# Loading of the layer-0 output projection weights in pieces, the matching order of accumulation, and the semaphore counts around it

A Trainium2 kernel in raw Bass, reviewed for correctness before it was run.

## The reference

~~~python
import math
import jax, jax.numpy as jnp
from jax import lax
import numpy as np
D_MODEL = 1024
BATCH = 1
SEQ = 1024
DEPTH = 2
DEC_BATCH = 8
DEC_SEQ = 16
PAST_LEN = 1024
CHUNK = 64
N_EVEN = (DEPTH + 1) // 2
N_ODD = DEPTH // 2
EPS = 1e-6
CONV_W = 4
NEG_INF = -1e30
LRU_WIDTH = D_MODEL // 2
LRU_HEADS = 8
LRU_BLOCK = LRU_WIDTH // LRU_HEADS
LRU_C = 8.0
HEAD_DIM = 64
ATT_HEADS = (D_MODEL // 2) // HEAD_DIM
ATT_KV_HEADS = 2
ATT_GROUP = ATT_HEADS // ATT_KV_HEADS
WINDOW = 128
ROT_DIM = HEAD_DIM // 4
ROPE_THETA = 500000.0
ATT_WIDTH = ATT_HEADS * HEAD_DIM
KV_WIDTH = ATT_KV_HEADS * HEAD_DIM
EVEN_IN = 2 * LRU_WIDTH + ATT_WIDTH + 2 * KV_WIDTH + ATT_WIDTH
EVEN_MIX = LRU_WIDTH + ATT_WIDTH
EVEN_SPLITS = (LRU_WIDTH, 2 * LRU_WIDTH, 2 * LRU_WIDTH + ATT_WIDTH,
               2 * LRU_WIDTH + ATT_WIDTH + KV_WIDTH, 2 * LRU_WIDTH + ATT_WIDTH + 2 * KV_WIDTH)
GDN_DK = 128
GDN_DV = 128
GDN_HEADS = D_MODEL // GDN_DV
GDN_KW = GDN_HEADS * GDN_DK
GDN_VW = GDN_HEADS * GDN_DV
GDN_CONV_CH = 2 * GDN_KW + GDN_VW
ODD_IN = GDN_CONV_CH + GDN_VW + 2 * GDN_HEADS
ODD_SPLITS = (GDN_CONV_CH, GDN_CONV_CH + GDN_VW, GDN_CONV_CH + GDN_VW + GDN_HEADS)
kernel_name = "hybrid_streaming_encoder_step"
def rms_norm(x, g):
    xf = x.astype(jnp.float32)
    y = xf * lax.rsqrt(jnp.mean(xf * xf, axis=-1, keepdims=True) + EPS)
    return (y * g.astype(jnp.float32)).astype(x.dtype)
def l2_normalize(x):
    return x * lax.rsqrt(jnp.sum(x * x, axis=-1, keepdims=True) + EPS)
def modulate(c, mod_w, mod_b):
    mod = jnp.dot(jax.nn.silu(c), mod_w) + mod_b
    shift, scale, gate = jnp.split(mod, 3, axis=-1)
    return shift[:, None], scale[:, None], gate[:, None]
def causal_dwconv(u, buf, w):
    t = u.shape[1]
    ext = jnp.concatenate([buf.astype(u.dtype), u], axis=1)
    y = ext[:, 0:t] * w[0]
    for j in range(1, CONV_W):
        y = y + ext[:, j:j + t] * w[j]
    return y, ext[:, t:]
def partial_rope(x, pos):
    half = ROT_DIM // 2
    inv = ROPE_THETA ** (-(jnp.arange(half, dtype=jnp.float32) * 2.0 / ROT_DIM))
    ang = pos.astype(jnp.float32)[:, None] * inv[None, :]
    cos = jnp.cos(ang)[None, :, None, :]
    sin = jnp.sin(ang)[None, :, None, :]
    xf = x.astype(jnp.float32)
    x1 = xf[..., :half]
    x2 = xf[..., half:ROT_DIM]
    out = jnp.concatenate([x1 * cos - x2 * sin, x2 * cos + x1 * sin, xf[..., ROT_DIM:]], axis=-1)
    return out.astype(x.dtype)
def rg_lru(x, h0, w_a, b_a, w_x, b_x, lam):
    bsz, t, _ = x.shape
    xf = x.astype(jnp.float32)
    xb = xf.reshape(bsz, t, LRU_HEADS, LRU_BLOCK)
    r = jax.nn.sigmoid(jnp.einsum('bthi,hij->bthj', xb, w_a.astype(jnp.float32)).reshape(bsz, t, LRU_WIDTH) + b_a)
    i = jax.nn.sigmoid(jnp.einsum('bthi,hij->bthj', xb, w_x.astype(jnp.float32)).reshape(bsz, t, LRU_WIDTH) + b_x)
    log_a = -LRU_C * r * jax.nn.softplus(-lam.astype(jnp.float32))
    a = jnp.exp(log_a)
    gated_x = jnp.sqrt(-jnp.expm1(2.0 * log_a)) * (i * xf)
    def combine(lhs, rhs):
        a_l, b_l = lhs
        a_r, b_r = rhs
        return a_l * a_r, a_r * b_l + b_r
    a_cum, h_zero = lax.associative_scan(combine, (a, gated_x), axis=1)
    h = h_zero + a_cum * h0.astype(jnp.float32)[:, None]
    return h.astype(x.dtype), h[:, -1].astype(x.dtype)
def sink_window_attention(q, k, v, k_past, v_past, n_past_valid, sinks):
    bsz, t = q.shape[:2]
    cb = min(CHUNK, t)
    nb = t // cb
    m = WINDOW + cb
    k_ext = jnp.concatenate([k_past.astype(k.dtype), k], axis=1)
    v_ext = jnp.concatenate([v_past.astype(v.dtype), v], axis=1)
    idx = jnp.arange(nb)[:, None] * cb + jnp.arange(m)[None, :]
    kb = jnp.take(k_ext, idx, axis=1)
    vb = jnp.take(v_ext, idx, axis=1)
    qb = q.reshape(bsz, nb, cb, ATT_KV_HEADS, ATT_GROUP, HEAD_DIM)
    s = jnp.einsum('bnqhgd,bnmhd->bnhgqm', qb, kb,
                   preferred_element_type=jnp.float32) * (HEAD_DIM ** -0.5)
    valid = idx >= (WINDOW - n_past_valid)
    s = jnp.where(valid[None, :, None, None, None, :], s, NEG_INF)
    sink = sinks.astype(jnp.float32).reshape(ATT_KV_HEADS, ATT_GROUP)[None, None, :, :, None, None]
    mx = jnp.maximum(jnp.max(s, axis=-1, keepdims=True), sink)
    p = jnp.exp(s - mx)
    p = p / (jnp.sum(p, axis=-1, keepdims=True) + jnp.exp(sink - mx))
    o = jnp.einsum('bnhgqm,bnmhd->bnqhgd', p.astype(v.dtype), vb)
    return o.reshape(bsz, t, ATT_WIDTH)
def unit_lower_inverse(a, n):
    t = jnp.broadcast_to(jnp.eye(n, dtype=a.dtype), a.shape)
    p = -a
    n_steps = (n - 1).bit_length()
    for step in range(n_steps):
        t = t + jnp.matmul(t, p)
        if step + 1 < n_steps:
            p = jnp.matmul(p, p)
    return t
def gated_delta_rule(q, k, v, g, beta, s0):
    bsz, t, h, _ = q.shape
    dv = v.shape[-1]
    cb = min(CHUNK, t)
    nc = t // cb
    def chunks(a):
        a = a.reshape(bsz, nc, cb, h, -1)
        return jnp.transpose(a, (1, 0, 3, 2, 4))
    qc, kc, vc = chunks(q), chunks(k), chunks(v)
    gc = chunks(g[..., None])[..., 0]
    bc = chunks(beta[..., None])[..., 0]
    gcum = jnp.cumsum(gc, axis=-1)
    strict = jnp.tril(jnp.ones((cb, cb), dtype=bool), -1)
    incl = jnp.tril(jnp.ones((cb, cb), dtype=bool))
    diff = gcum[..., :, None] - gcum[..., None, :]
    decay_strict = jnp.where(strict, jnp.exp(jnp.where(strict, diff, 0.0)), 0.0)
    decay_incl = jnp.where(incl, jnp.exp(jnp.where(incl, diff, 0.0)), 0.0)
    k_beta = kc * bc[..., None]
    a_mat = jnp.einsum('nbhid,nbhjd->nbhij', k_beta, kc) * decay_strict
    t_mat = unit_lower_inverse(a_mat, cb)
    w = jnp.matmul(t_mat, k_beta * jnp.exp(gcum)[..., None])
    u = jnp.matmul(t_mat, vc * bc[..., None])
    qk = jnp.einsum('nbhid,nbhjd->nbhij', qc, kc) * decay_incl
    def step(state, inp):
        q_i, k_i, w_i, u_i, qk_i, g_i = inp
        v_new = u_i - jnp.einsum('bhck,bhkv->bhcv', w_i, state)
        o_i = (jnp.einsum('bhck,bhkv->bhcv', q_i * jnp.exp(g_i)[..., None], state)
               + jnp.einsum('bhcj,bhjv->bhcv', qk_i, v_new))
        g_last = g_i[..., -1:]
        k_dec = k_i * jnp.exp(g_last - g_i)[..., None]
        state = state * jnp.exp(g_last)[..., None] + jnp.einsum('bhck,bhcv->bhkv', k_dec, v_new)
        return state, o_i
    s_final, o = lax.scan(step, s0, (qc, kc, w, u, qk, gcum))
    o = jnp.transpose(o, (1, 0, 3, 2, 4)).reshape(bsz, t, h, dv)
    return o, s_final
def even_layer(x, c, conv_buf, h0, k_past, v_past, n_past_valid, pos0,
               mod_w, mod_b, norm_pre, norm_post, w_in, conv_w, conv_b,
               w_a, b_a, w_x, b_x, lam, sinks, w_out):
    bsz, t, _ = x.shape
    shift, scale, gate = modulate(c, mod_w, mod_b)
    hmod = rms_norm(x, norm_pre) * (1.0 + scale) + shift
    u = jnp.dot(hmod, w_in)
    x_a, g_a, q, k, v, g_b = jnp.split(u, EVEN_SPLITS, axis=-1)
    xc, new_buf = causal_dwconv(x_a, conv_buf, conv_w)
    h, h_last = rg_lru(xc + conv_b, h0, w_a, b_a, w_x, b_x, lam)
    y_a = h * jax.nn.silu(g_a)
    pos = pos0 + jnp.arange(t, dtype=jnp.int32)
    q = partial_rope(q.reshape(bsz, t, ATT_HEADS, HEAD_DIM), pos)
    k = partial_rope(k.reshape(bsz, t, ATT_KV_HEADS, HEAD_DIM), pos)
    v = v.reshape(bsz, t, ATT_KV_HEADS, HEAD_DIM)
    y_b = sink_window_attention(q, k, v, k_past, v_past, n_past_valid, sinks) * jax.nn.silu(g_b)
    y = jnp.dot(jnp.concatenate([y_a, y_b], axis=-1), w_out)
    x = x + gate * rms_norm(y, norm_post)
    return x, new_buf, h_last, k, v
def odd_layer(x, c, conv_buf, s0, mod_w, mod_b, norm_pre, norm_post, w_in,
              conv_w, a_log, dt_bias, head_norm, w_out):
    bsz, t, _ = x.shape
    shift, scale, gate = modulate(c, mod_w, mod_b)
    hmod = rms_norm(x, norm_pre) * (1.0 + scale) + shift
    u = jnp.dot(hmod, w_in)
    qkv, z, b, a = jnp.split(u, ODD_SPLITS, axis=-1)
    qkv_c, new_buf = causal_dwconv(qkv, conv_buf, conv_w)
    qkv_c = jax.nn.silu(qkv_c).astype(jnp.float32)
    q, k, v = jnp.split(qkv_c, (GDN_KW, 2 * GDN_KW), axis=-1)
    q = l2_normalize(q.reshape(bsz, t, GDN_HEADS, GDN_DK)) * (GDN_DK ** -0.5)
    k = l2_normalize(k.reshape(bsz, t, GDN_HEADS, GDN_DK))
    v = v.reshape(bsz, t, GDN_HEADS, GDN_DV)
    beta = jax.nn.sigmoid(b.astype(jnp.float32))
    g = -jnp.exp(a_log.astype(jnp.float32)) * jax.nn.softplus(a.astype(jnp.float32) + dt_bias)
    o, s_new = gated_delta_rule(q, k, v, g, beta, s0.astype(jnp.float32))
    o = rms_norm(o, head_norm) * jax.nn.silu(z.reshape(bsz, t, GDN_HEADS, GDN_DV).astype(jnp.float32))
    y = jnp.dot(o.reshape(bsz, t, GDN_VW).astype(x.dtype), w_out)
    x = x + gate * rms_norm(y, norm_post)
    return x, new_buf, s_new.astype(x.dtype)
def setup_inputs(seed: int = 0) -> dict:
    key = jax.random.key(seed)
    ks = iter(jax.random.split(key, 48))
    f32 = jnp.float32
    def nrm(shape, scale):
        return jax.random.normal(next(ks), shape, f32) * scale
    x_prompt = nrm((BATCH, SEQ, D_MODEL), 1.0)
    x_sample = nrm((DEC_BATCH, DEC_SEQ, D_MODEL), 1.0)
    state_lru_conv = nrm((N_EVEN, DEC_BATCH, CONV_W - 1, LRU_WIDTH), 1.0)
    state_lru_h = nrm((N_EVEN, DEC_BATCH, LRU_WIDTH), 0.5)
    cache_swa_k = nrm((N_EVEN, DEC_BATCH, WINDOW, ATT_KV_HEADS, HEAD_DIM), 1.0)
    cache_swa_v = nrm((N_EVEN, DEC_BATCH, WINDOW, ATT_KV_HEADS, HEAD_DIM), 1.0)
    state_gdn_conv = nrm((N_ODD, DEC_BATCH, CONV_W - 1, GDN_CONV_CH), 1.0)
    state_gdn_s = nrm((N_ODD, DEC_BATCH, GDN_HEADS, GDN_DK, GDN_DV), GDN_DK ** -0.5)
    c_prompt = nrm((BATCH, D_MODEL), 1.0)
    c_sample = nrm((DEC_BATCH, D_MODEL), 1.0)
    ev_mod_w = nrm((N_EVEN, D_MODEL, 3 * D_MODEL), 0.2 * D_MODEL ** -0.5)
    ev_mod_b = nrm((N_EVEN, 3 * D_MODEL), 0.02)
    ev_norm_pre = 1.0 + nrm((N_EVEN, D_MODEL), 0.02)
    ev_norm_post = 1.0 + nrm((N_EVEN, D_MODEL), 0.02)
    ev_w_in = nrm((N_EVEN, D_MODEL, EVEN_IN), D_MODEL ** -0.5)
    lru_conv_w = nrm((N_EVEN, CONV_W, LRU_WIDTH), CONV_W ** -0.5)
    lru_conv_b = nrm((N_EVEN, LRU_WIDTH), 0.02)
    lru_w_a = nrm((N_EVEN, LRU_HEADS, LRU_BLOCK, LRU_BLOCK), LRU_BLOCK ** -0.5)
    lru_b_a = nrm((N_EVEN, LRU_WIDTH), 0.02)
    lru_w_x = nrm((N_EVEN, LRU_HEADS, LRU_BLOCK, LRU_BLOCK), LRU_BLOCK ** -0.5)
    lru_b_x = nrm((N_EVEN, LRU_WIDTH), 0.02)
    u_lam = jax.random.uniform(next(ks), (N_EVEN, LRU_WIDTH), f32, 0.9, 0.999)
    lru_lambda = jnp.log(u_lam) - jnp.log1p(-u_lam)
    swa_sinks = nrm((N_EVEN, ATT_HEADS), 1.0)
    ev_w_out = nrm((N_EVEN, EVEN_MIX, D_MODEL), EVEN_MIX ** -0.5)
    od_mod_w = nrm((N_ODD, D_MODEL, 3 * D_MODEL), 0.2 * D_MODEL ** -0.5)
    od_mod_b = nrm((N_ODD, 3 * D_MODEL), 0.02)
    od_norm_pre = 1.0 + nrm((N_ODD, D_MODEL), 0.02)
    od_norm_post = 1.0 + nrm((N_ODD, D_MODEL), 0.02)
    od_w_in = nrm((N_ODD, D_MODEL, ODD_IN), D_MODEL ** -0.5)
    gdn_conv_w = nrm((N_ODD, CONV_W, GDN_CONV_CH), CONV_W ** -0.5)
    gdn_a_log = jnp.log(jax.random.uniform(next(ks), (N_ODD, GDN_HEADS), f32, 1.0, 16.0))
    dt = jnp.exp(jax.random.uniform(next(ks), (N_ODD, GDN_HEADS), f32, math.log(1e-3), math.log(1e-1)))
    gdn_dt_bias = dt + jnp.log(-jnp.expm1(-dt))
    gdn_head_norm = 1.0 + nrm((N_ODD, GDN_DV), 0.02)
    od_w_out = nrm((N_ODD, GDN_VW, D_MODEL), GDN_VW ** -0.5)
    return {
        'x_prompt': x_prompt, 'x_sample': x_sample,
        'state_lru_conv': state_lru_conv, 'state_lru_h': state_lru_h,
        'cache_swa_k': cache_swa_k, 'cache_swa_v': cache_swa_v,
        'state_gdn_conv': state_gdn_conv, 'state_gdn_s': state_gdn_s,
        'c_prompt': c_prompt, 'c_sample': c_sample,
        'ev_mod_w': ev_mod_w, 'ev_mod_b': ev_mod_b, 'ev_norm_pre': ev_norm_pre, 'ev_norm_post': ev_norm_post,
        'ev_w_in': ev_w_in, 'lru_conv_w': lru_conv_w, 'lru_conv_b': lru_conv_b,
        'lru_w_a': lru_w_a, 'lru_b_a': lru_b_a, 'lru_w_x': lru_w_x, 'lru_b_x': lru_b_x,
        'lru_lambda': lru_lambda, 'swa_sinks': swa_sinks, 'ev_w_out': ev_w_out,
        'od_mod_w': od_mod_w, 'od_mod_b': od_mod_b, 'od_norm_pre': od_norm_pre, 'od_norm_post': od_norm_post,
        'od_w_in': od_w_in, 'gdn_conv_w': gdn_conv_w, 'gdn_a_log': gdn_a_log, 'gdn_dt_bias': gdn_dt_bias,
        'gdn_head_norm': gdn_head_norm, 'od_w_out': od_w_out,
    }
def reference(x_prompt, x_sample, state_lru_conv, state_lru_h, cache_swa_k, cache_swa_v,
              state_gdn_conv, state_gdn_s, c_prompt, c_sample,
              ev_mod_w, ev_mod_b, ev_norm_pre, ev_norm_post, ev_w_in, lru_conv_w, lru_conv_b,
              lru_w_a, lru_b_a, lru_w_x, lru_b_x, lru_lambda, swa_sinks, ev_w_out,
              od_mod_w, od_mod_b, od_norm_pre, od_norm_post, od_w_in, gdn_conv_w, gdn_a_log,
              gdn_dt_bias, gdn_head_norm, od_w_out):
    xp, xs = x_prompt, x_sample
    bp = xp.shape[0]
    lru_conv_p, lru_conv_s, lru_h_p, lru_h_s = [], [], [], []
    swa_k_p, swa_k_s, swa_v_p, swa_v_s = [], [], [], []
    gdn_conv_p, gdn_conv_s, gdn_s_p, gdn_s_s = [], [], [], []
    for layer in range(DEPTH):
        if layer % 2 == 0:
            e = layer // 2
            ew = (ev_mod_w[e], ev_mod_b[e], ev_norm_pre[e], ev_norm_post[e], ev_w_in[e],
                  lru_conv_w[e], lru_conv_b[e], lru_w_a[e], lru_b_a[e], lru_w_x[e], lru_b_x[e],
                  lru_lambda[e], swa_sinks[e], ev_w_out[e])
            zero_buf = jnp.zeros((bp, CONV_W - 1, LRU_WIDTH), xp.dtype)
            zero_h = jnp.zeros((bp, LRU_WIDTH), xp.dtype)
            zero_kv = jnp.zeros((bp, WINDOW, ATT_KV_HEADS, HEAD_DIM), xp.dtype)
            xp, buf_p, h_p, k_p, v_p = even_layer(xp, c_prompt, zero_buf, zero_h, zero_kv, zero_kv, 0, 0, *ew)
            xs, buf_s, h_s, k_s, v_s = even_layer(xs, c_sample, state_lru_conv[e], state_lru_h[e],
                                                  cache_swa_k[e], cache_swa_v[e], WINDOW, PAST_LEN, *ew)
            lru_conv_p.append(buf_p)
            lru_conv_s.append(buf_s)
            lru_h_p.append(h_p)
            lru_h_s.append(h_s)
            swa_k_p.append(k_p[:, -WINDOW:])
            swa_v_p.append(v_p[:, -WINDOW:])
            swa_k_s.append(k_s)
            swa_v_s.append(v_s)
        else:
            o = layer // 2
            ow = (od_mod_w[o], od_mod_b[o], od_norm_pre[o], od_norm_post[o], od_w_in[o],
                  gdn_conv_w[o], gdn_a_log[o], gdn_dt_bias[o], gdn_head_norm[o], od_w_out[o])
            zero_buf = jnp.zeros((bp, CONV_W - 1, GDN_CONV_CH), xp.dtype)
            zero_s = jnp.zeros((bp, GDN_HEADS, GDN_DK, GDN_DV), jnp.float32)
            xp, buf_p, st_p = odd_layer(xp, c_prompt, zero_buf, zero_s, *ow)
            xs, buf_s, st_s = odd_layer(xs, c_sample, state_gdn_conv[o], state_gdn_s[o], *ow)
            gdn_conv_p.append(buf_p)
            gdn_conv_s.append(buf_s)
            gdn_s_p.append(st_p)
            gdn_s_s.append(st_s)
    return (xp, xs,
            jnp.stack(lru_conv_p), jnp.stack(lru_conv_s),
            jnp.stack(lru_h_p), jnp.stack(lru_h_s),
            jnp.stack(swa_k_p), jnp.stack(swa_k_s),
            jnp.stack(swa_v_p), jnp.stack(swa_v_s),
            jnp.stack(gdn_conv_p), jnp.stack(gdn_conv_s),
            jnp.stack(gdn_s_p), jnp.stack(gdn_s_s))
_drawn_inputs = setup_inputs
def setup_inputs(seed=0):
    import zlib
    import numpy as np
    out = dict(_drawn_inputs(seed))
    spreads = {}
    factors = {'ev_norm_pre': 2.755,
     'ev_norm_post': 8.0,
     'lru_b_a': 8.0,
     'lru_b_x': 7.57,
     'swa_sinks': 8.0,
     'od_norm_post': 8.0,
     'gdn_head_norm': 8.0}
    for name, (base, spread) in spreads.items():
        noise = np.random.default_rng([zlib.crc32(name.encode()), seed]).standard_normal(out[name].shape)
        drawn = base * np.exp(spread * noise) if base else spread * noise
        out[name] = __import__('jax').numpy.asarray(drawn.astype(out[name].dtype))
    for name, factor in factors.items():
        out[name] = (out[name] * factor).astype(out[name].dtype)
    return out
~~~

## The kernel before

This version passed the check below.

Parts that the change does not touch are left out, as marked.

~~~python
from contextlib import ExitStack
import numpy as np
import concourse.bass as bass
from concourse import mybir
F32 = mybir.dt.float32
ALU = mybir.AluOpType
ACT = mybir.ActivationFunctionType
AX = mybir.AxisListType
P = 128
D = 1024
KT = D // P
SEQ, NS, DS = 1024, 8, 16
NT = SEQ // P + 1
TOK = NT * P
NC = TOK // 3
LW = 512
LM = LW // P
H = 8
HD = 64
TAPS = 4
PRE = TAPS - 1
UW = PRE + SEQ + NS * (PRE + DS)
UC = UW - PRE
US = PRE + SEQ
EPS = 1e-6
LN4 = float(np.log(4.0))
NEG = -1e30
WIN = 128
def wait(eng, sem, value):
    eng.wait_ge(sem, value)
    if not isinstance(value, int):
        eng.sem_inc(PASSED[eng.engine], 1)
PASSED = {}
TURN_BANK = (6, 7, 5, 6)
BA_GROUPS = 6
BA_PARTS = ((2, 0, 0, NC), (2, 64, NC, 2 * NC), (3, 0, 2 * NC, 5 * NC // 2), (3, 64, 5 * NC // 2, TOK))
TURNED = {(4, 1): 0, (5, 0): 1, (5, 1): 2, (6, 0): 3, (6, 1): 4, (7, 0): 5, (7, 1): 6, (8, 1): 7}
NORMED = {3: (0, 1), 4: (2, 3), 5: (4, 5), 6: (6,), 7: (7,), 8: (8,)}
HELD = 4
GROUPS, GB = 12, 9
ORDER = (1, 0, 2, 3)
UPPER = 8
SAMPLE_DVE = {"kqs": 1, "r": 2, "vn": 3, "vm": 4, "o": 5, "state": 6}
SAMPLE_MM = {"kqs": 1, "turn": 2, "tr": 3, "o": 4, "kv": 5}
ACT_STEP = {"c_th": 1, "sp_ln": 2, "ba_ln": 3, "rows_ready": 4, "ca_exp": 5}
DVE_STEP = {"mod_zero0": 1, "sc_ready": 2, "l_const": 3, "mod_zero1": 4, "columns1": 5, "gl_ready": 6,
            "ca_arg": 7, "ca_ready": 8}
X_PIECES = ((0, 1), (1, 3), (3, 6), (6, 9))
SLOTS = ([3, 3, 2, 3, 2, 3, 2, 3] + [3, 3] + [3, 3]
         + [2, 2] + [2, 2, 2] * 2 + [2, 2, 3] * 3 + [2, 2, 2] + [2, 2, 4]
         + [4, 4, 4])
TAIL = len(SLOTS) - 4
def _spans():
    assert sum(SLOTS) == GROUPS * 8
    ends = [sum(SLOTS[:p + 1]) for p in range(len(SLOTS))]
    return list(zip([0] + ends, ends))
SPANS = _spans()
def products(p):
    for i in range(*SPANS[p]):
        if i < UPPER:
            yield 0, GROUPS * 8 - UPPER + i
        else:
            yield 1, i - UPPER
def ended(p):
    return [(dh, j // 8) for dh, j in products(p) if j % 8 == 7] if p >= 0 else []
EARLY = (0, 1, 2, 3, 8)
LATE = (4, 5, 6, 7)
FIRST = 3
def shares(p):
    if p >= FIRST:
        for i in range(2 * (p - FIRST), 2 * (p - FIRST) + 2):
            yield divmod(i, KT - 1)
assert 2 * (len(SLOTS) - FIRST) == 2 * len(EARLY) * (KT - 1)
SLOT_OF = {g: p for p in range(len(SLOTS)) for dh, g in ended(p) if dh}
TANH = {SLOT_OF[2] + TAPS + 1: 0, SLOT_OF[5] + TAPS + 1: 1, len(SLOTS) - 1: 2}
assert SLOT_OF[8] + TAPS <= len(SLOTS) - 1
class Count:
    def __init__(self, eng, sem):
        self.eng, self.sem, self.n = eng, sem, 0
        self.last = sem, 0
    def mark(self, ins):
        self.n += 1
        self.last = self.sem, self.n
        return ins.then_inc(self.sem, 1)
    def tell(self, ins, sem, value):
        self.last = sem, value
        return ins.then_inc(sem, 1)
    def sync(self):
        wait(self.eng, *self.last)
def tiles(n, body):
    for i in range(n):
        body(i)
def nine(body):
    for t in range(NT):
        body(t, t % 2, t // 2)
def past(t, n):
    return not isinstance(t, int) or t >= n
def bc(ap, axis, n):
    a = ap.unsqueeze(axis)
    shape = list(a.shape)
    shape[axis] = n
    return a.broadcast_to(shape)
def encoder(nc, I, O):
    ctx = ExitStack()
    with ctx:
        sem_made = {}
        def sem(name):
            if name not in sem_made:
                sem_made[name] = ctx.enter_context(nc.semaphore(name))
            return sem_made[name]
        ARENA = 53200
        mem = ctx.enter_context(nc.sbuf_tensor("mem", [P, ARENA], F32))
        psum = ctx.enter_context(nc.psum_tensor("psum", [P, 8, 512], F32))
        at = [0]
        def take(*shape):
            n = int(np.prod(shape))
            ap = mem[:, at[0]:at[0] + n]
            at[0] += n
            assert at[0] <= ARENA, at[0]
            if len(shape) > 1:
# ... lines 121 to 124 left out
        HT = take(KT, TOK)
        YT = take(KT, TOK)
# ... lines 127 to 134 left out
        X = take(NT, D)
# ... lines 136 to 138 left out
        wout_at = at[0]
        wout = take(KT, D)
        at[0] += 2 * D
        xh = take(2, D)
# ... lines 143 to 153 left out
        UA = take(LM, UW)
# ... lines 155 to 179 left out
        SS = take(8, 2 * WIN)
        PT = take(2, 4, P)
# ... lines 182 to 186 left out
        CV = take(3, UW)
# ... lines 188 to 192 left out
        RR, VN, QE, SP = take(P), take(P), take(P), take(P)
# ... lines 194 to 201 left out
        EE = take(NT, P)
        UM = take(NT - 1, P)
        kd_at = at[0]
        KD, VB, EQ, YF = take(NT, P), take(NT, P), take(NT, P), take(NT, P)
        XW = take(NT - 1, 64)
        SS1 = take(NS, P)
        VM = take(2, P)
        KQS = take(2, P)
# ... lines 210 to 214 left out
        CA = take(4, NT, H)
        EG = take(H, 16)
        MU = take(2, P)
        CW = take(3 * H, TAPS)
# ... lines 219 to 222 left out
        OO = VB
# ... lines 224 to 238 left out
        XT = take(2, D)
        assert at[0] <= kd_at
        PART = HT.rearrange("p k t -> p (k t)").rearrange("p (t d) -> p t d", d=D)
        x1_dram = nc.dram_tensor("x1_dram", (P, NT, D), F32, kind="Internal").ap()
        row_dram = nc.dram_tensor("row_dram", (H, TOK), F32, kind="Internal").ap()
        eg_dram = nc.dram_tensor("eg_dram", (H, 16), F32, kind="Internal").ap()
        block = ctx.enter_context(nc.Block())
        B = lambda b: psum[:, b, :]
        @block.sync
        def _(sp):
            PASSED[sp.engine] = sem("sp_passed")
            for ap, name in ((ident, "ident"), (cT, "cT"), (npre, "npre")):
                sp.dma_start(ap, I[name]).then_inc(sem("const_in"), 16)
            def mod_rows(l):
                sp.wait_ge(sem("dve_step"), DVE_STEP[f"mod_zero{l}"])
                sp.dma_start(modb[0:9], I["modb"][l:l + 1, :].broadcast_to([9, 3 * D])
                             ).then_inc(sem("modb_in"), 16)
                for g in range(4):
                    sp.dma_start(fold[32 * g:32 * g + 9], I["ident"][0:9, 0:9]
                                 ).then_inc(sem("modb_in"), 16)
                for g in range(4):
                    sp.dma_start(sel[32 * g:32 * g + 9], I["sel"]).then_inc(sem("modb_in"), 16)
                sp.dma_start(npost, I["npost"][l:l + 1, :].broadcast_to([P, D])
                             ).then_inc(sem("modb_in"), 16)
            def mod_loads(l, n):
                if n >= 2:
                    sp.wait_ge(sem("mod_mm"), 6 * l + n - 1)
                sp.dma_start(mw[l][:, n % 2], I["modw"][l, n]).then_inc(sem(f"mw_in{n % 2}"), 16)
            for q, (a, b) in enumerate(X_PIECES):
                sp.dma_start(X[:, a:b], I["x"][:, a:b]).then_inc(sem(f"x_in{q}"), 16)
            for n in range(2):
                mod_loads(0, n)
            mod_rows(0)
            for n in range(2, 4):
                mod_loads(0, n)
            for c in range(2):
                sp.dma_start(w0[:, c], I["w0"][c]).then_inc(sem(f"w0_in{c}"), 16)
            for n in range(4, 6):
                mod_loads(0, n)
            sp.dma_start(wqkv, I["wqkv"]).then_inc(sem("wqkv_in"), 16)
            for c in (2, 3):
                sp.wait_ge(sem("xa_mm"), 3 * (c - 1))
                sp.dma_start(w0[:, c % 2], I["w0"][c]).then_inc(sem(f"w0_in{c % 2}"), 16)
            sp.wait_ge(sem("xa_mm"), 9)
            sp.dma_start(w0[:, 0], I["w0"][4]).then_inc(sem("w0_in0"), 16)
            sp.wait_ge(sem("mod_done"), 1)
            sp.wait_ge(sem("n_tp"), NT)
            for ap, name in ((cw0, "cw0"), (gbias, "gbias"), (lam, "lam"), (h0, "h0")):
                sp.dma_start(ap, I[name]).then_inc(sem("lru_in"), 16)
            for m in range(LM):
                sp.dma_start(UA[:, m, US:].rearrange("p (s u) -> p s u", s=NS)[:, :, 0:PRE],
                             I["cs0"][:, m]).then_inc(sem("lru_in"), 16)
            for m in range(LM):
                if m:
                    sp.wait_ge(sem("l_mm"), 6 * m)
                sp.dma_start(gw, I["gw"][m]).then_inc(sem("gw_in"), 16)
                for q in range(2):
                    if m == 0 and q == 0:
                        continue
                    if m == 0:
                        sp.wait_ge(sem("xa_mm"), 12)
                    else:
                        sp.wait_ge(sem("g_mm"), 6 * m + 3 * q - 3)
                    sp.dma_start(w0[:, q], I["w0"][m * 2 + 4 + q]).then_inc(sem(f"w0_in{q}"), 16)
            sp.wait_ge(sem("xc_ready"), LM)
            sp.wait_ge(sem("hist0"), 2 * LM)
            sp.dma_start(amask, I["amask"]).then_inc(sem("att_in"), 16)
            sp.dma_start(rope, I["rope"]).then_inc(sem("att_in"), 16)
            sp.dma_start(kc, I["kc"]).then_inc(sem("att_in"), 16)
            sp.dma_start(vc, I["vc"]).then_inc(sem("att_in"), 16)
            sp.dma_start(sinkP, I["sinkP"].broadcast_to([P, 8])).then_inc(sem("att_in"), 16)
            sp.dma_start(sinkS, I["sinkS"]).then_inc(sem("att_in"), 16)
            sp.dma_start(O["cb0"], cb0).then_inc(sem("out0"), 16)
            sp.wait_ge(sem("l_y"), LM)
            sp.dma_start(O["hc"], hc).then_inc(sem("out0"), 16)
            sp.dma_start(smask.rearrange("p s k -> p (s k)"),
                         I["smask"].broadcast_to([P, NS * 2 * WIN])).then_inc(sem("att_in"), 16)
            wo_d = 6
            sp.wait_ge(sem("g_mm"), 6 * LM)
            sp.dma_start(wout[:, wo_d:], I["wout"][0, :, wo_d:]).then_inc(sem("wout_in"), 16)
            for q, t in enumerate((7, 8)):
                sp.wait_ge(sem("rope_done"), t + 1)
                sp.dma_start(O["kout"][q], QK[:, 8:10]).then_inc(sem("kout"), 16)
            for q, t in enumerate((7, 8)):
                sp.dma_start(O["vout"][q], V[:, t + 1]).then_inc(sem("out0"), 16)
            sp.wait_ge(sem("qkv_mm"), NT)
            sp.dma_start(wout[:, 0:wo_d], I["wout"][0, :, 0:wo_d]).then_inc(sem("wout_in"), 16)
            sp.wait_ge(sem("wout_in"), 32)
            mod_loads(1, 0)
            mod_loads(1, 1)
            sp.wait_ge(sem("o_ev"), NT)
            sp.wait_ge(sem("out0"), 64)
            sp.wait_ge(sem("kout"), 32)
            mod_rows(1)
            for ap, name in ((wba, "wba"), (reset[0:H], "reset"), (nega[0:H], "alog"), (dtb[0:H], "dtb")):
                sp.dma_start(ap, I[name]).then_inc(sem("ba_in"), 16)
            for n in range(2, 6):
                mod_loads(1, n)
            def weights(h, m):
                sp.dma_start(wr[m], I["w1"][h * 4 + m]).then_inc(sem(f"w1_in{m}"), 16)
            def keep(t):
                sp.wait_ge(sem("x1_done"), t + 1)
                sp.dma_start(x1_dram[:, t], X[:, t]).then_inc(sem("x1_out0" if t < HELD else "x1_out1"), 16)
            for t in range(3):
                keep(t)
            sp.wait_ge(sem("mod_ev"), 12)
            for m in ORDER[:2]:
                weights(0, m)
            for t in range(3, NT - 1):
                keep(t)
            sp.wait_ge(sem("out_mm"), NT)
            for m in ORDER[2:]:
                weights(0, m)
            keep(NT - 1)
            sp.wait_ge(sem("mod_done"), 2)
            sp.wait_ge(sem("n_tp"), 2 * NT)
            sp.wait_ge(sem("x1_out0"), 16 * HELD)
            sp.wait_ge(sem("x1_out1"), 16 * (NT - HELD))
            for ap, src in ((MU, I["maskU"][:, :, 1]), (M8, I["mask8"]), (CW, I["cw1"]), (HN, I["hn"])):
                sp.dma_start(ap, src).then_inc(sem("l1_in"), 16)
            for q in range(4):
                r = slice(32 * q, 32 * q + 32)
                sp.dma_start(LMc[r], I["lmask"][0:32, 0:5, 0:32]).then_inc(sem("l1_in"), 16)
                sp.dma_start(IDc[r], I["ident"][0:32, 0:32]).then_inc(sem("l1_in"), 16)
            def history(h):
                for i in range(3):
                    sp.dma_start(U1[:, i, US:].rearrange("p (s u) -> p s u", s=NS)[:, :, 0:PRE],
                                 I["cs1"][:, bass.ds(h * 3 + ORDER[i], 1)]
                                 .rearrange("p a s u -> p (a s) u")).then_inc(sem("cs_in"), 16)
            history(0)
            sp.wait_ge(sem("act_step"), ACT_STEP["rows_ready"])
            sp.dma_start(row_dram, GR[0:H, 1]).then_inc(sem("rows_out"), 16)
            sp.dma_start(eg_dram, GL[0:H]).then_inc(sem("rows_out"), 16)
            sp.wait_ge(sem("rows_out"), 32)
            sp.wait_ge(sem("col_tr"), 1)
            sp.dma_start(EG.rearrange("p h g -> p (h g)"),
                         eg_dram.rearrange("(a h) g -> a (h g)", a=1).broadcast_to([P, H * 16])
                         ).then_inc(sem("l1_in"), 16)
            def rows(h):
                sp.dma_start(EE.rearrange("p c t -> p (c t)"),
                             row_dram[bass.ds(h, 1)].broadcast_to([P, TOK])
                             ).then_inc(sem("rowb_in"), 16)
            rows(0)
            for i in range(3):
                sp.wait_ge(sem("pj_mm"), 3 * i + 3)
                weights(1, ORDER[i])
            def head(h, ahead):
                if not (isinstance(h, int) and h == 0):
                    sp.wait_ge(sem("ss_out"), 16 * h)
                sp.dma_start(SS1, I["gs"][bass.ds(h, 1)].rearrange("a p s v -> p (a s) v")
                             ).then_inc(sem("ss_in"), 16)
                if not ahead:
                    sp.wait_ge(sem("pj_mm"), 12 * H - 3)
                    for k in range(KT):
                        if k in (3, 5, 7):
                            sp.wait_ge(sem("s1_ready"), 3 * H + (k - 7) // 2)
                        sp.dma_start(w1out[k], I["wout"][1, :, k]
                                     ).then_inc(sem("wout1_in" if k < KT - 1 else "wout_in"), 16)
                    sp.wait_ge(sem("hist1"), 6 * H)
                    sp.dma_start(O["cb1"], CB1).then_inc(sem("out1"), 16)
                if ahead:
                    sp.wait_ge(sem("s1_ready"), 3 * h + 3)
                    history(h + 1)
                    sp.wait_ge(sem("pj_mm"), 12 * h + 12)
                    weights(h + 1, 3)
                    sp.wait_ge(sem("eq_ready"), 3 * h + 3)
                    rows(h + 1)
                for i in range(3):
# ... lines 407 to 438 left out
        def _(pool):
# ... lines 440 to 443 left out
            def norm(l, t, slot):
                T = l * NT + t
# ... lines 446 to 568 left out
        def _(pe):
# ... lines 570 to 592 left out
                pe.wait_ge(sem("n_xh"), l * NT + t + 1)
                if past(t, 2):
                    pe.wait_ge(sem("n_ev"), l * NT + t - 1)
                elif l:
                    pe.wait_ge(sem("dve_step"), DVE_STEP["columns1"])
                for k in range(KT):
                    i = tr(B(4 + 2 * slot + k // 4)[:, (k % 4) * P:(k % 4 + 1) * P],
                           xh[:, slot, k * P:(k + 1) * P])
                i.then_inc(sem("n_tp"), 1)
            pe.wait_ge(sem("const_in"), 48)
            for t in range(NT):
                norm(0, t, t % 2)
            pe.wait_ge(sem("dve_step"), DVE_STEP["sc_ready"])
            for n in range(4):
                mod_chunk(0, n, n % 2, n // 2, n)
            pe.wait_ge(sem("modb_in"), 16 * 10)
            pe.wait_ge(sem("mod_ev"), 4)
            pe.wait_ge(sem("n_ev"), NT)
            mod_turn()
            pe.wait_ge(sem("n_ev"), NT)
            def project(c, slot, sname, wait):
                for n in range(3):
                    wait(n)
                    for k in range(KT):
                        if sname == "xa_mm" and c == 0 and n == 0:
                            pe.wait_ge(sem("h_mod"), k + 1)
                        i = mm(B(slot * 3 + n)[:, 0:NC], w0[:, slot, k], HT[:, k, n * NC:(n + 1) * NC],
                               start=(k == 0), stop=(k == KT - 1))
                    i.then_inc(sem(sname), 1)
            def xa_turn(c, n):
                if c == 0:
                    pe.wait_ge(sem("h_mod"), KT if n < 2 else KT + 1)
                elif c >= 2:
                    pe.wait_ge(sem("xa_ev"), 3 * c + n - 5)
            for c in range(4):
                pe.wait_ge(sem(f"w0_in{c % 2}"), 16 * (c // 2 + 1))
                project(c, c % 2, "xa_mm", lambda n: xa_turn(c, n) if c or n else None)
                if c == 0:
                    mod_chunk(0, 4, 0, 2, 6)
                    mod_chunk(0, 5, 1, 2, 7)
                if c == 1:
                    pe.wait_ge(sem("mod_ev"), 6)
                    gate_turn(0, 6)
                if c == 2:
                    pe.wait_ge(sem("gate_ev"), 1)
                    gate_turn(1, 6)
            def gates(m):
                pe.wait_ge(sem("gw_in"), 16 * m + 16)
                pe.wait_ge(sem("xc_ready"), m + 1)
                if m == 0:
                    pe.wait_ge(sem("mod_done"), 1)
                for i in range(6):
                    if m or i >= 2:
                        pe.wait_ge(sem("lz_ev"), 6 * m + i - 1)
                    mm(B(6 + i % 2)[:, 0:NC], gw[:, i // 3], xc[:, (i % 3) * NC:(i % 3 + 1) * NC],
                       start=True, stop=True).then_inc(sem("l_mm"), 1)
                for q in range(2):
                    pe.wait_ge(sem(f"w0_in{q}"), 16 * m + 48)
                    project(m, q, "g_mm",
                            lambda n: pe.wait_ge(sem("xa_ev"), 6 + 3 * q + n + 1) if m == 0
                            else pe.wait_ge(sem("g_ev"), 6 * m + 3 * q + n - 5))
            tiles(LM, gates)
            pe.wait_ge(sem("wqkv_in"), 16)
            hcol = lambda k, t: HT[:, k, t * P:(t + 1) * P]
            def kv(t, lo, hi):
                if lo == 0:
                    if t:
                        pe.wait_ge(sem("qkv_ev"), t)
                    else:
                        pe.wait_ge(sem("g_ev"), 6 * LM - 4)
                for k in range(lo, hi):
                    mm(B(1)[:, 0:256], hcol(k, t), wqkv[:, k, 512:], start=(k == 0), stop=(k == KT - 1))
            def queries(t):
                for k in range(KT):
                    i = mm(B(0), hcol(k, t), wqkv[:, k, 0:512], start=(k == 0), stop=(k == KT - 1))
                i.then_inc(sem("qkv_mm"), 1)
            def out(t, slot):
                if past(t, 2):
                    pe.wait_ge(sem("out_ev"), t - 1)
                for n in range(2):
                    for k in range(KT):
                        i = mm(B(2 * slot + n), YT[:, k, t * P:(t + 1) * P], wout[:, k, n * 512:(n + 1) * 512],
                               start=(k == 0), stop=(k == KT - 1))
                    if n == 1:
                        i.then_inc(sem("out_mm"), 1)
                    if (t, n) == (4, 0):
                        pe.wait_ge(sem("mod_ev"), 12)
                        mod_turn()
                    if (t, n) in TURNED:
                        u = TURNED[t, n]
                        norm(1, u, u % 2)
            def att(t):
                first = isinstance(t, int) and t == 0
                sample = isinstance(t, int) and t == NT - 1
                pe.wait_ge(sem("rope_done"), t + 1)
                if first:
                    pe.wait_ge(sem("g_ev"), 6 * LM)
                    pe.wait_ge(sem("kv_zero"), 2)
                else:
                    pe.wait_ge(sem("qT_ev"), t)
                    pe.wait_ge(sem("s_add"), 2 * t)
                for j in range(4):
                    tr(B(2)[:, j * P:(j + 1) * P], QK[:, 2 * j:2 * j + 2].rearrange("p v d -> p (v d)"))
                tr(B(4)[:, 0:P], QK[:, 8:10].rearrange("p v d -> p (v d)")).then_inc(sem("qk_tp"), 1)
                if not sample:
                    kv(t + 1, 0, 3)
                pe.wait_ge(sem("qT_ev"), t + 1)
                if first:
                    pe.wait_ge(sem("lz_ev"), 6 * LM)
                for q in range(2):
                    for j in (2 * q, 2 * q + 1):
                        for v in range(2):
                            vs = slice(v * HD, (v + 1) * HD)
                            if not sample:
                                i = mm(B(4 + 2 * q + v)[:, (j % 2) * 256:(j % 2 + 1) * 256], qT[vs, j],
                                       kT[vs, t * P:(t + 2) * P], start=True, stop=True)
                                continue
                            for a in range(2):
                                w = qT.rearrange("p j t -> p (j t)")[vs, (2 * j + a) * 64:(2 * j + a + 1) * 64]
                                mm(B(4 + j)[vs, a * 256:a * 256 + P], w, kc[vs, 2 * j + a],
                                   start=True, stop=True)
                                i = mm(B(4 + j)[vs, a * 256 + P:a * 256 + 256], w,
                                       kT[vs, NT * P:(NT + 1) * P], start=True, stop=True)
                    i.then_inc(sem("s_mm"), 1)
                if not sample:
                    kv(t + 1, 3, KT)
                    queries(t + 1)
                else:
                    pe.wait_ge(sem("wout_in"), 32)
                    pe.wait_ge(sem("l_y"), LM)
                    out(0, 0)
                def turn(u):
                    pe.wait_ge(sem("p_norm"), 4 * t + u + 1)
                    if u == 3:
                        pe.wait_ge(sem("pt_ev"), 4 * t + 1)
                    elif not first:
                        pe.wait_ge(sem("pt_ev"), 4 * t)
                    for a in range(2):
                        n = 2 * u + a if sample else 4 * a + u
                        for w in range(2):
                            i = tr(B(TURN_BANK[u])[:, (2 * a + w) * P:(2 * a + w + 1) * P],
                                   SS[:, n, w * P:(w + 1) * P])
                    i.then_inc(sem("pt_tp"), 1)
                def weigh(u):
                    pe.wait_ge(sem("pt_ev"), 4 * t + u + 1)
                    if u == 0 and not first:
                        pe.wait_ge(sem("o_ev"), t)
                    for a in range(2):
                        for v in range(2):
                            vs = slice(v * HD, (v + 1) * HD)
                            if sample:
                                s = 2 * u + a
                                o = B(3)[vs, s * HD:(s + 1) * HD]
                                mm(o, vc[:, s, vs], PT[:, u % 2, 2 * a, vs], start=True, stop=False)
                                i = mm(o, V[:, NT, vs], PT[:, u % 2, 2 * a + 1, vs],
                                       start=False, stop=True)
                            else:
                                i = mm(B(3)[vs, u * P:(u + 1) * P], V[:, t + a, vs], PT[:, u % 2, 2 * v + a],
                                       start=(a == 0), stop=(a == 1))
                    i.then_inc(sem("pv_mm"), 1)
                turn(0)
                turn(1)
                turn(2)
                weigh(0)
                turn(3)
                for u in range(1, 4):
                    weigh(u)
            kv(0, 0, KT)
            queries(0)
            tiles(NT, att)
            pe.wait_ge(sem("o_ev"), NT)
            for t in range(1, NT):
                out(t, t % 2)
                if t <= 3:
                    for n in (2 * t - 2, 2 * t - 1):
                        mod_chunk(1, n, n % 2, n // 2, 4 + n % 2)
            def ba(pair):
                for k in range(KT):
                    for bank, r, a, b in pair:
                        i = mm(B(bank)[r:r + 40, 0:b - a], wba[:, k], HT[:, k, a:b],
                               start=(k == 0), stop=(k == KT - 1))
                i.then_inc(sem("ba_mm"), 1)
            def product(h, j):
                g, k = divmod(j, KT)
                i, n = divmod(g, 3)
                m = ORDER[i]
                if k == 0:
                    if n == 0:
                        pe.wait_ge(sem(f"w1_in{m}"), 16 * h + 16)
                    if g < 2:
                        if not (isinstance(h, int) and h == 0):
                            pe.wait_ge(sem("z_ev"), 3 * h + g - 1)
                    elif g < 11:
                        pe.wait_ge(sem("pj_ev"), 9 * h + g - 1)
                    else:
                        pe.wait_ge(sem("z_ev"), 3 * h + 1)
                x = mm(B(g % 2)[:, 0:NC], wr[m][:, k], HT[:, k, n * NC:(n + 1) * NC],
                       start=(k == 0), stop=(k == KT - 1))
                if k == KT - 1:
                    x.then_inc(sem("pj_mm"), 1)
            col = lambda m, k: S1[:, m, k * P:(k + 1) * P]
            at_ = lambda bk, i: B(bk)[:, i * P:(i + 1) * P]
            strips = [slice(32 * q, 32 * q + 32) for q in range(4)]
            def fill(h, p, ahead):
                for dh, j in products(p):
                    if ahead or not dh:
                        product(h + dh, j)
                if not ahead:
                    for u, k in shares(p):
                        share(u, k)
            def share(u, k):
                t, n = EARLY[u // 2], u % 2
                if k == 0:
                    if u == 0:
                        pe.wait_ge(sem("y1_done"), 3 * H - 3)
                        pe.wait_ge(sem("z_ev"), 3 * H)
                        pe.wait_ge(sem("wout1_in"), 16 * (KT - 1))
                    elif u >= 2:
                        pe.wait_ge(sem("part_ev"), u - 1)
                x = mm(B(n), YT[:, k, t * P:(t + 1) * P], w1out[k][:, n * 512:(n + 1) * 512],
                       start=(k == 0), stop=(k == KT - 2))
                if k == KT - 2:
                    x.then_inc(sem("part_mm"), 1)
            def out1(i, t, ks):
                if i == 0:
                    pe.wait_ge(sem("part_ev"), 2 * len(EARLY))
                    pe.wait_ge(sem("wout_in"), 48)
                elif i == 1:
                    pe.wait_ge(sem("sample_dve"), 6 * H)
                else:
                    pe.wait_ge(sem("out_ev"), NT + i - 1)
                for n in range(2):
                    for k in ks:
                        if k == KT - 1:
                            pe.wait_ge(sem("y1_done"), 3 * H - 1 if t in EARLY else 3 * H)
                        x = mm(B(4 * (i % 2) + n), YT[:, k, t * P:(t + 1) * P],
                               w1out[k][:, n * 512:(n + 1) * 512], start=(k == ks[0]), stop=(k == ks[-1]))
                x.then_inc(sem("out_mm"), 1)
            def gram_tiles(bank, m):
                for k in range(NT):
                    for r in strips:
                        a = col(m, k)[:, r]
                        x = mm(B(bank)[r, 32 * k:32 * k + 32], a, a, start=True, stop=True)
                return x
            def transposes(bank, m, ks, name, at=0):
                for i, k in enumerate(ks):
                    x = tr(at_(bank, at + i), col(m, k))
                x.then_inc(sem(name), 1)
            def pairs(bank, m, n, ks, name, at=0):
                for i, k in enumerate(ks):
                    x = mm(at_(bank, at + i), col(m, k), col(n, k), start=True, stop=True)
                x.then_inc(sem(name), 1)
            def gram_k(h):
                pe.wait_ge(sem("s1_ready"), 3 * h + 1)
                if not (isinstance(h, int) and h == 0):
                    pe.wait_ge(sem("sample_dve"), 6 * h)
                gram_tiles(5, 0).then_inc(sem("gc_mm"), 1)
            def gram_q(h):
                first = isinstance(h, int) and h == 0
                pe.wait_ge(sem("s1_ready"), 3 * h + 2)
                if not first:
                    pe.wait_ge(sem("st_ready"), 8 * h)
                gram_tiles(6, 1).then_inc(sem("qc_mm"), 1)
            def turn_k(h):
                if not (isinstance(h, int) and h == 0):
                    pe.wait_ge(sem("y1_done"), 3 * h - 1)
                transposes(2, 0, range(4), "tk")
                transposes(4, 0, (8,), "tk")
            def rest(h, ahead):
                first = isinstance(h, int) and h == 0
                lo, hi = range(4), range(4, 8)
                L = 6 * h
                def extra(n):
                    if n == 0:
                        if not first:
                            outputs(h - 1, 2, range(4, 8), 3)
                    elif n == 1:
                        if not first:
                            wait(pe, sem("y1_done"), 3 * h)
                        transposes(3, 0, hi, "tk")
                        pe.wait_ge(sem("s1_ready"), 3 * h + 3)
                        pe.wait_ge(sem("kd_ready"), 3 * h + 2)
                        transposes(4, 2, (8,), "tv", 1)
                        pairs(4, 0, 1, (8,), "gq_mm", 2)
                    elif n == 2:
                        pairs(2, 0, 0, lo, "gram_mm")
                    elif n == 3:
                        pe.wait_ge(sem("kd_ready"), 3 * h + 3)
                        pairs(3, 0, 0, hi, "gram_mm")
                    elif n == 4:
                        pe.wait_ge(sem("vb_ready"), 3 * h + 1)
                        pe.wait_ge(sem("eq_ready"), 3 * h + 1)
                        transposes(4, 2, lo, "tv")
                    elif n == 5:
                        pe.wait_ge(sem("umf_ready"), 2 * h + 1)
                        transposes(2, 2, hi, "tv")
                    elif n == 6:
                        pe.wait_ge(sem("umf_ready"), 2 * h + 2)
                        pairs(3, 0, 1, lo, "gq_mm")
                    else:
                        pe.wait_ge(sem("vb_ready"), 3 * h + 2)
                        pairs(4, 0, 1, hi, "gq_mm")
                for lv in range(1, 5):
                    n = NT if lv < 4 else NT - 1
                    wait(pe, sem("lv_ready"), 4 * h + lv)
                    if lv == 1:
                        wait(pe, sem("x0_ready"), h + 1)
# ... lines 900 to 1059 left out
        def _(act):
# ... lines 1061 to 1261 left out
            def rest(h, ahead):
                L = 6 * h
# ... lines 1264 to 1363 left out
        def _(dve):
# ... lines 1365 to 1664 left out
            def silu(h, m):
                dve.wait_ge(sem("th1"), 3 * h + m + 1)
                T = U1[:, m, PRE:]
# ... lines 1668 to 1747 left out
            def rest(h, ahead):
                L = 6 * h
# ... lines 1750 to 1917 left out
def _shape_constants():
# ... lines 1919 to 1934 left out
    pos = np.concatenate([np.arange(SEQ), np.tile(1024 + np.arange(DS), NS)]).astype(np.float32)
# ... lines 1936 to 1957 left out
def _lay_out(a):
# ... lines 1959 to 1977 left out
    wo = np.concatenate([wo[:512], wo[512:][pair]])
    d["wout"] = np.stack([_rows(wo), _rows(a["od_w_out"][0])])
    d["cw0"] = np.ascontiguousarray(np.stack(
        [_cols(a["lru_conv_w"][0, j]) for j in range(TAPS)] + [_cols(a["lru_conv_b"][0])], 2))
# ... lines 1982 to 2011 left out
_OUTS = {"y": (P, NT, D), "cb0": (P, LM, 1 + NS, PRE), "hc": (P, LM, 1 + NS), "kout": (2, P, 2, HD),
# ... lines 2013 to 2027 left out
def kernel(**inputs):
# ... lines 2029 to 2032 left out
    ins = {k: nc.dram_tensor(k, v.shape, F32, kind="ExternalInput").ap() for k, v in arrays.items()}
    outs = {k: nc.dram_tensor(k, shape, F32, kind="ExternalOutput").ap() for k, shape in _OUTS.items()}
# ... lines 2035 to 2038 left out
~~~

## The change

The load of the first six row blocks of the layer-0 output weights is split into three DMAs of two blocks, each with a semaphore of its own. The first output tile multiplies blocks 6 and 7 first, because they were loaded earlier, then waits for each further pair just before using it. TensorE can therefore start the first output tile while the rest of the weights are still arriving. Waits on the older shared semaphore are lowered to match its smaller number of increments.

~~~diff
--- before.py
+++ after.py
@@ -36,8 +36,9 @@
 BA_PARTS = ((2, 0, 0, NC), (2, 64, NC, 2 * NC), (3, 0, 2 * NC, 5 * NC // 2), (3, 64, 5 * NC // 2, TOK))
 TURNED = {(4, 1): 0, (5, 0): 1, (5, 1): 2, (6, 0): 3, (6, 1): 4, (7, 0): 5, (7, 1): 6, (8, 1): 7}
 NORMED = {3: (0, 1), 4: (2, 3), 5: (4, 5), 6: (6,), 7: (7,), 8: (8,)}
 HELD = 4
+WOUT_ORDER = (6, 7, 0, 1, 2, 3, 4, 5)
 GROUPS, GB = 12, 9
 ORDER = (1, 0, 2, 3)
 UPPER = 8
 SAMPLE_DVE = {"kqs": 1, "r": 2, "vn": 3, "vm": 4, "o": 5, "state": 6}
@@ -321,10 +322,12 @@
                 sp.dma_start(O["kout"][q], QK[:, 8:10]).then_inc(sem("kout"), 16)
             for q, t in enumerate((7, 8)):
                 sp.dma_start(O["vout"][q], V[:, t + 1]).then_inc(sem("out0"), 16)
             sp.wait_ge(sem("qkv_mm"), NT)
-            sp.dma_start(wout[:, 0:wo_d], I["wout"][0, :, 0:wo_d]).then_inc(sem("wout_in"), 16)
-            sp.wait_ge(sem("wout_in"), 32)
+            for q in range(3):
+                sp.dma_start(wout[:, 2 * q:2 * q + 2], I["wout"][0, :, 2 * q:2 * q + 2]
+                             ).then_inc(sem(f"wout_in{q}"), 16)
+            sp.wait_ge(sem("wout_in2"), 16)
             mod_loads(1, 0)
             mod_loads(1, 1)
             sp.wait_ge(sem("o_ev"), NT)
             sp.wait_ge(sem("out0"), 64)
@@ -669,11 +672,13 @@
             def out(t, slot):
                 if past(t, 2):
                     pe.wait_ge(sem("out_ev"), t - 1)
                 for n in range(2):
-                    for k in range(KT):
+                    for k in WOUT_ORDER:
+                        if t == 0 and n == 0 and k in (0, 2, 4):
+                            pe.wait_ge(sem(f"wout_in{k // 2}"), 16)
                         i = mm(B(2 * slot + n), YT[:, k, t * P:(t + 1) * P], wout[:, k, n * 512:(n + 1) * 512],
-                               start=(k == 0), stop=(k == KT - 1))
+                               start=(k == WOUT_ORDER[0]), stop=(k == WOUT_ORDER[-1]))
                     if n == 1:
                         i.then_inc(sem("out_mm"), 1)
                     if (t, n) == (4, 0):
                         pe.wait_ge(sem("mod_ev"), 12)
@@ -717,9 +722,9 @@
                 if not sample:
                     kv(t + 1, 3, KT)
                     queries(t + 1)
                 else:
-                    pe.wait_ge(sem("wout_in"), 32)
+                    pe.wait_ge(sem("wout_in"), 16)
                     pe.wait_ge(sem("l_y"), LM)
                     out(0, 0)
                 def turn(u):
                     pe.wait_ge(sem("p_norm"), 4 * t + u + 1)
@@ -815,9 +820,9 @@
                     x.then_inc(sem("part_mm"), 1)
             def out1(i, t, ks):
                 if i == 0:
                     pe.wait_ge(sem("part_ev"), 2 * len(EARLY))
-                    pe.wait_ge(sem("wout_in"), 48)
+                    pe.wait_ge(sem("wout_in"), 32)
                 elif i == 1:
                     pe.wait_ge(sem("sample_dve"), 6 * H)
                 else:
                     pe.wait_ge(sem("out_ev"), NT + i - 1)
~~~

## The check

The check is the build for the chip, then a run in the instruction-level simulator with its race detector on. The run must end, and the outputs must be finite and agree with the reference within bounds. The ways it can end:

A. it passes
B. a data race: two accesses to the same memory (SBUF, PSUM or DRAM) that nothing orders, a PSUM bank conflict among them
C. a semaphore race: a wait that different increments can meet, or an increment or clear that is not ordered with a wait and can change what the wait sees
D. deadlock or hang: instructions wait on each other for ever, whether the build finds the cycle, the simulator stops, or the run times out
E. NaN or inf turns up in an output or on the way
F. wrong values: finite, but they differ from the reference by more than the check allows
G. a read of memory that was never written or still holds another tile's data, or an access out of bounds
H. the build refuses the kernel: no space, an operand or instruction that the hardware rules do not allow, or a check of the builder such as low-precision accumulation
I. the chip stops the program with an error

## The review, before the run

**Counts on `wout_in`.** Before, three DMAs raised it: blocks 6–7, blocks 0–5, and the last layer-1 block (`"wout1_in" if k < KT - 1 else "wout_in"`). The thresholds were 32 and 48. Now only the first and last raise it, to 16 and then 32. The attention branch waits for 16 and `out1` waits for 32, so both agree. The last-block DMA sits under `if not ahead`, behind `sp.wait_ge(sem("pj_mm"), 12 * H - 3)`. TensorE reaches that count only after it has passed the wait for 16, so the second increment cannot meet the first wait.

**Counts on `wout_in0..2`.** Each has one DMA and reaches 16. TensorE waits for all three, and the sync engine waits for `wout_in2` only. No visible code uses these names otherwise; `wout1_in` is a different string.

**Weights read before arrival.** `WOUT_ORDER` is 6, 7, 0, 1, 2, 3, 4, 5. Blocks 6–7 are covered by `wout_in` ≥ 16. Blocks 0–1, 2–3 and 4–5 are preceded by the waits at k = 0, 2 and 4. These run only for `t == 0 and n == 0`. `out(0, 0)` is TensorE's first call of `out`, so every later half and tile follows in program order.

**Accumulation.** `start` is true at k = 6 and `stop` at k = 5, for both n and every t. The eight products still form one group per bank. A wait inside the group is harmless, since no other matmul enters bank 0 in between. The sum is only reassociated, which is fp32 rounding.

**Ordering lost on TensorE.** The old wait for 32 also carried what the sync engine knew when it issued the second load: `rope_done` 9, `qkv_mm` 9, `l_y` and `g_mm`. Blocks 6 and 7 now write bank 0 without that edge. In `att(8)` TensorE itself waits for `rope_done` 9 and `qT_ev` 9. It produces `qkv_mm` and `g_mm`, and it still waits for `l_y` before `out(0, 0)`. Nothing it needs came only through the load.

**`YT` read in the new order.** Blocks 6–7 of tile 0 are attention outputs. `att(7)` waited for `o_ev` ≥ 7 before its first weighting, so tile 0 is finished. Blocks 0–3 are covered by `l_y` ≥ LM.

**Ordering lost on the sync engine.** It no longer waits on the semaphores of the load of blocks 6–7 or of the first two pieces. This is the place that deserves the least trust, because the allocation of `mw[1]` is not shown. `mod_loads(1, 0)` and `mod_loads(1, 1)` follow, but layer-1 modulation chunks run between output tiles 1 to 3 while `wout` is read until tile 8. `mw[1]` must therefore already be disjoint from `wout`. The old wait added DMA completion only, with no fact about a compute engine. Later reuse of the `wout` space needs TensorE's reads to be over; for example, `weights(0, m)` for `ORDER[2:]` waits for `out_mm` NT. TensorE signals that after consuming all four loads, so their completion is included.

**Overwriting `wqkv`.** All three pieces remain behind `sp.wait_ge(sem("qkv_mm"), NT)`. The ninth increment comes from `queries(8)` in `att(7)`, so the guard is unchanged.

**Deadlock.** The pieces need `qkv_mm` 9 and `rope_done` 9. Neither depends on `out(0, 0)`. Every load is issued before the sync engine blocks on `wout_in2`.

**Shapes.** `wout[:, 2*q:2*q+2]` and `I["wout"][0, :, 2*q:2*q+2]` are both [128, 2, 1024]. The slices 0–1, 2–3 and 4–5 plus 6–7 cover all eight blocks without overlap.

**Resources.** Three more semaphores are made. The visible names number roughly a hundred, against the 256 per core that the Trainium skill's overview gives. A wait on `wout_in` in an unseen engine block would break, but those blocks have no evident reason to read it.

Chances: A 93%, B 3%, C 1%, D 1%, E 0.3%, F 0.7%, G 0.5%, H 0.4%, I 0.1%.

Forecast: A

## The result

The version passed the check. It also gave the right result on a Trainium2 chip.

## An earlier try

An earlier version of this change deadlocked:

~~~text
DeadlockException: Deadlock detected!
simulate(): machine quiescent with 17 timeline(s) still parked — deadlock:
  core 0 I-1022: parked on SemWait { wait: SyncWait { sync_type: semaphore, id: 173, ant_name: Some("o_ss"), wait_mode: sem_ge_imm, wait_value: Some(10), wait_reg: None }, receive_overhead_ns: 35 }
  core 0 I-1024: parked on DeviceAcquire { device: Engine { engine: Pool, component: WAIT_STAGE }, role: OTHER, parts: DeviceParts { mask: 65535, mode: 0 } }
  core 0 I-1026: parked on DeviceAcquire { device: Engine { engine: Pool, component: WAIT_STAGE }, role: OTHER, parts: DeviceParts { mask: 65535, mode: 0 } }
  core 0 I-1028: parked on DeviceAcquire { device: Engine { engine: Pool, component: WAIT_STAGE }, role: OTHER, parts: DeviceParts { mask: 65535, mode: 0 } }
  core 0 I-1030: parked on DeviceAcquire { device: Engine { engine: Pool, component: WAIT_STAGE }, role: OTHER, parts: DeviceParts { mask: 65535, mode: 0 } }
  core 0 I-1032: parked on DeviceAcquire { device: Engine { engine: Pool, component: WAIT_STAGE }, role: OTHER, parts: DeviceParts { mask: 65535, mode: 0 } }
[cut]
~~~

From that version to this one:

~~~diff
--- before.py
+++ after.py
@@ -815,19 +815,19 @@
                     elif u >= 2:
                         pe.wait_ge(sem("part_ev"), u - 1)
                 x = mm(B(n), YT[:, k, t * P:(t + 1) * P], w1out[k][:, n * 512:(n + 1) * 512],
                        start=(k == 0), stop=(k == KT - 2))
                 if k == KT - 2:
                     x.then_inc(sem("part_mm"), 1)
             def out1(i, t, ks):
                 if i == 0:
                     pe.wait_ge(sem("part_ev"), 2 * len(EARLY))
-                    pe.wait_ge(sem("wout_in"), 48)
+                    pe.wait_ge(sem("wout_in"), 32)
                 elif i == 1:
                     pe.wait_ge(sem("sample_dve"), 6 * H)
                 else:
                     pe.wait_ge(sem("out_ev"), NT + i - 1)
                 for n in range(2):
                     for k in ks:
                         if k == KT - 1:
                             pe.wait_ge(sem("y1_done"), 3 * H - 1 if t in EARLY else 3 * H)
                         x = mm(B(4 * (i % 2) + n), YT[:, k, t * P:(t + 1) * P],
~~~

## Which parts matter

Each of these was run through the same check:

- the change without its part at lines 325 to 326 (from `sp.dma_start(wout[:, 0:wo_d], I["wout"][0, :, 0:wo_d]).then_inc(sem("w`) of the kernel before: deadlocked ("DeadlockException: Deadlock detected! / simulate(): machine quiescent with 56 timeline(s) still parked — deadlock: /   core 0 I-10184: parked on SemWait { wait: SyncWait { sync_type: semaphore, id: 199, ant_name: Some("pt_tp"), wait_mode: sem_ge_imm, wait_value: Some(33), wait_reg: None }, receive_overhead_ns: 4 }")
- the change without its part at lines 673 to 675 (from `for k in range(KT):`) of the kernel before: failed with a data race ("RaceCondition: Single-core race (core 0) / READ(mem) without proper synchronization with prior op WRITE(mem) that updates wout_in0 to 16, but this READ only waited on wout_in0 >= 0. The prior op is SDMA packets on HWDGE queue of SP (qSPDynamicHW) engines 0,1,2,3,4,5,6,7,8,9,10,11,12,13,14,15 (#62 on engine 0). / Prior Instruction I-141 :  SP DMACopy wait:S[qkv_mm]>=9 out=[dt.float32@mem_set+30264:[[53200, 128], [1, 2048]]] in=[dt.float32@wout_set:[[8192, 128], [1, 2048]]] queue=qSPDynamicHW mode=Copy oob_is_err=True cce_op=AluOpType.bypass single_packet=")
- the change without its part at lines 721 to 721 (from `pe.wait_ge(sem("wout_in"), 32)`) of the kernel before: deadlocked ("DeadlockException: Deadlock detected! / simulate(): machine quiescent with 21 timeline(s) still parked — deadlock: /   core 0 I-10186: parked on SemWait { wait: SyncWait { sync_type: semaphore, id: 202, ant_name: Some("pt_tp"), wait_mode: sem_ge_imm, wait_value: Some(33), wait_reg: None }, receive_overhead_ns: 4 }")

## Why

**The shared semaphore.** Before the change three DMAs raised `wout_in`: blocks 6–7, blocks 0–5, and the last layer-1 block. Now the middle load uses `sem(f"wout_in{q}")`, so `wout_in` reaches only 16 and then 32. The two waits in TensorE's code became `pe.wait_ge(sem("wout_in"), 16)` in `att` and `pe.wait_ge(sem("wout_in"), 32)` in `out1`. Each needed lowering, and the runs show both.

- **The earlier try.** It kept 48 in `out1`, while all the DMAs together give 32, so that wait could never be met. Correcting that one number is the whole difference to the passing version. The first printed parked line is a wait for `o_ss` of 10, which is NT + 1. That fits a layer-1 output that never came, though the log is cut and the code that raises `o_ss` is left out.
- **The run with 32 left in `att`.** TensorE reaches this wait in the last trip, before `out(0, 0)`. The second increment comes from a load further on in the sync engine's code, behind `sp.wait_ge(sem("pj_mm"), 12 * H - 3)`. In the code shown TensorE raises `pj_mm` only in `product`, after all of `att`, so it waits for a load that waits for TensorE. The printed waiter wants `pt_tp` of 33. Eight trips of four `turn` calls give 32, so the missing increment is `turn(0)` of the ninth trip, which stands after this wait.

The same order shows that the second increment cannot satisfy the wait for 16 in place of the first.

**The three pieces.** Each piece has its own semaphore and one DMA, so 16 means that this piece has landed. The wait `pe.wait_ge(sem(f"wout_in{k // 2}"), 16)` stands at k = 0, 2 and 4 of the first half of the first tile. Later halves and tiles follow in TensorE's program order. Without the new loop the run failed with a race: the read "only waited on wout_in0 >= 0". The report names the first piece only; in the code shown TensorE has no other wait that covers the second and third pieces before the first tile either.

Without the three-piece load nothing raises `wout_in0`. TensorE would stop inside `out(0, 0)`, again before `turn(0)` of the ninth trip, and the printed waiter again wants `pt_tp` of 33.

**The accumulation group.** The flags moved with the order: `start=(k == WOUT_ORDER[0])` and `stop=(k == WOUT_ORDER[-1])`. Had `start` stayed at k = 0, blocks 6 and 7 would have been multiplied first and then overwritten. The Trainium skill's PSUM page says that a first matmul clears the bank's written-bits and overwrites. This slip was not run. The new order changes only how an fp32 sum is associated, and the outputs stayed within the bounds.

**The weaker wait on the sync engine.** It now waits for `wout_in2` alone, no longer on the semaphores of blocks 6–7 and the first two pieces. The loads of `mw[1]` that follow must not share memory with `wout`, because `wout` is read up to the ninth tile. Its address is left out, but the run with the race detector on reported no conflict.

**Not settled.** No run isolates the weaker sync wait, since removing that hunk also removed the three loads. No timing is shown, so nothing says whether the earlier start saves time.

## On a chip

The simulator alone would leave open how real DMA completions interleave: the skill's DMA page says that completion is not in issue order and that only the full 16 means the data has landed, and the code waits for 16 on a separate semaphore per piece. Here a run on a Trainium2 chip also gave the right result, though the number of runs is not shown.

## The review in hindsight

The forecast was right. The deciding step was "Counts on `wout_in`", which listed the DMAs that still raise the semaphore, matched both lowered thresholds, and argued that "the second increment cannot meet the first wait". The earlier try and the run with 32 left in `att` show that both numbers mattered. The step "Weights read before arrival" was confirmed, for the first piece, by the race that appeared without the new loop.

The paragraph on `YT` has a small gap. It covers blocks 6–7 and 0–3 and omits 4–5. The line `wo = np.concatenate([wo[:512], wo[512:][pair]])` puts blocks 4–7 in the attention half, so the same `o_ev` argument covers them.

On reuse of the `wout` space the review cites only `weights(0, m)` for `ORDER[2:]`. The clean run with the race detector on covers the other uses of that space.

## What to carry to other kernels

When a DMA moves from a shared semaphore to one of its own, list every remaining increment of the old semaphore and recompute every wait on it, including waits far away in a later phase: one stale threshold deadlocked the earlier try, and another deadlocked a run with a part left out. When a load is cut into pieces that are waited for one by one, give each piece its own semaphore and wait for the full 16 before the first use. When the order of accumulation changes, move the start and stop flags to the new first and last product, since a start in mid-group overwrites what came before.
